# A change to a kernel

A Trainium2 kernel in Tile for eight cores. Each change is traced through the code before it is run; then its result is given, and at the end why.

## The inputs

From the reference program:

~~~python
D_MODEL = 1024
BATCH = 1
SEQ = 1024
DEPTH = 1
GRID_W = 64
CTX_LEN = 256
N_FOURIER_GROUPS = 4
FOURIER_GROUP_W = 128
FOURIER_W = N_FOURIER_GROUPS * FOURIER_GROUP_W
N_HEADS = 8
QK_NOPE = 64
QK_ROPE = 32
HEAD_QK = QK_NOPE + QK_ROPE
V_DIM = 64
Q_LORA = 256
KV_LORA = 128
MLA_W = N_HEADS * V_DIM
N_BRANCH = 2
D_FF = 4 * D_MODEL
D_IN = FOURIER_W + Q_LORA + KV_LORA + QK_ROPE + N_BRANCH * D_MODEL
ROPE_THETA = 10000.0
Q_BLOCK = 128
EPS = 1e-6
kernel_name = "hybrid_fourier_mla_dit_block"
_drawn_inputs = setup_float32
def setup_float32(seed: int = 0) -> dict:
    key = jax.random.key(0)
    ks = jax.random.split(key, 24)
    D, L = D_MODEL, DEPTH
    def w(k, shape, fan_in, mult=1.0):
        return jax.random.normal(k, shape, jnp.float32) * (mult * fan_in ** -0.5)
    def gain(k, shape):
        return 1.0 + 0.05 * jax.random.normal(k, shape, jnp.float32)
    return {
        "x": jax.random.normal(ks[0], (BATCH, SEQ, D), jnp.float32),
        "c": jax.random.normal(ks[1], (BATCH, D), jnp.float32),
        "ctx": jax.random.normal(ks[2], (BATCH, CTX_LEN, D), jnp.float32),
        "c_ctx": jax.random.normal(ks[3], (D,), jnp.float32),
        "ada_w": w(ks[4], (L, D, 6 * D), D, 0.5),
        "ada_b": 0.02 * jax.random.normal(ks[5], (L, 6 * D), jnp.float32),
        "norm1_g": gain(ks[6], (L, D)),
        "norm2_g": gain(ks[7], (L, D)),
        "w_in": w(ks[8], (L, D, D_IN), D),
        "b_gate": 0.02 * jax.random.normal(ks[9], (L, N_BRANCH * D), jnp.float32),
        "w_fourier": w(ks[10], (L, FOURIER_W, D), FOURIER_W),
        "q_norm_g": gain(ks[11], (L, Q_LORA)),
        "w_qb": w(ks[12], (L, Q_LORA, N_HEADS * HEAD_QK), Q_LORA),
        "kv_norm_g": gain(ks[13], (L, KV_LORA)),
        "w_kvb": w(ks[14], (L, KV_LORA, N_HEADS * (QK_NOPE + V_DIM)), KV_LORA),
        "q_gain": gain(ks[15], (L, HEAD_QK)),
        "k_gain": gain(ks[16], (L, HEAD_QK)),
        "w_mla_o": w(ks[17], (L, MLA_W, D), MLA_W),
        "w_out": w(ks[18], (L, D, D), D),
        "w_up": w(ks[19], (L, D, D_FF), D),
        "w_down": w(ks[20], (L, D_FF, D), D_FF),
    }
def setup_float32(seed=0):
    import zlib
    import numpy as np
    out = dict(_drawn_inputs(seed))
    spreads = {}
    factors = {'ctx': 8.0,
     'c_ctx': 6.662,
     'norm1_g': 7.972,
     'b_gate': 23.109,
     'q_norm_g': 8.0,
     'w_qb': 3.945,
     'kv_norm_g': 8.0,
     'q_gain': 8.0,
     'k_gain': 8.0,
     'norm2_g': 4.965}
    for name, (base, spread) in spreads.items():
        noise = np.random.default_rng([zlib.crc32(name.encode()), seed]).standard_normal(out[name].shape)
        drawn = base * np.exp(spread * noise) if base else spread * noise
        out[name] = __import__('jax').numpy.asarray(drawn.astype(out[name].dtype))
    for name, factor in factors.items():
        out[name] = (out[name] * factor).astype(out[name].dtype)
    return out
def setup_inputs():
    return {k: jnp.asarray(v).astype(jnp.bfloat16) for k, v in setup_float32(0).items()}
~~~

## The kernel

This version passes the check below. Parts that the changes do not touch are left out, as marked.

~~~python
import numpy as np
import ml_dtypes
import concourse.bass as bass
from concourse import mybir
BF = mybir.dt.bfloat16
F32 = mybir.dt.float32
F16 = mybir.dt.float16
ACTF = mybir.ActivationFunctionType
ALU = mybir.AluOpType
AX = mybir.AxisListType
CORES = ("core_a", "core_b", "hbm")
KB = 1024
def input_shard_spec():
    return {
        "x": (None, CORES, None),
        "ctx": (None, CORES, None),
        "c": (None, CORES),
        "c_ctx": (CORES,),
# ... lines 19 to 24 stand in the diff
    row, col = (n // 64).astype(np.float32), (n % 64).astype(np.float32)
    freqs = (10000.0 ** (-np.arange(8, dtype=np.float32) / 8)).astype(np.float32)
    ar, ac = row[:, None] * freqs[None], col[:, None] * freqs[None]
    ang = np.concatenate([ar, ar, ac, ac], axis=-1)
    return np.cos(ang).astype(np.float32), np.sin(ang).astype(np.float32)
def constants():
    cos, sin = rope_tables()
    sgn = np.array([-1.0] * 8 + [1.0] * 8 + [-1.0] * 8 + [1.0] * 8, np.float32)
    ktab = np.concatenate([cos, sin * sgn], axis=1)
    xr = np.ones((128, 16), np.float32)
    yc = np.ones((128, 64), np.float32)
    rows, cols = np.arange(16) * 64, np.arange(64)
# ... lines 37 to 53 left out
    ident = np.eye(128)
# ... lines 55 to 60 left out
    ch = np.concatenate([ident, np.cos(t2), -np.sin(t2), comb], axis=1)
# ... lines 62 to 67 left out
def _block(tc, nc, ins, outs):
# ... lines 69 to 75 left out
    PE, ACT, DVE, POOL, SP = nc.tensor, nc.scalar, nc.vector, nc.gpsimd, nc.sync
    SYNC = mybir.DependencyInfo(mybir.DependencyClass.Sync, mybir.DependencyReason.DATA)
    MUL, ADD, MAX, MIN = ALU.mult, ALU.add, ALU.max, ALU.min
    with (
        tc.sbuf_pool(name="arena", bufs=1) as arena,
        tc.sbuf_pool(name="shared", bufs=1) as shp,
        tc.sbuf_pool(name="misc", bufs=1) as mp,
        tc.psum_pool(name="ps", bufs=1) as psp,
    ):
# ... lines 85 to 94 stand in the diff
        ada2 = at([128, 4096], BF, "ada2", 64)
        w_qkv = at([128, 8, 416], BF, "w_qkv", 72)
# ... lines 97 to 105 left out
        ZT = at([128, 4, 256], F16, "ZT", 108)
# ... lines 107 to 112 left out
        table = at([128, 16, 64], F32, "table", 124)
        hT = at([128, 8, 160], F16, "hT", 128)
# ... lines 115 to 121 stand in the diff
        ya = at([128, 8, 128], BF, "ya", 145)
        yT = at([128, 8, 128], BF, "yT", 147)
        attT = at([128, 4, 128], F16, "attT", 149)
        rls = [at([128, 512], BF, f"rl{i}", 150 + i) for i in range(2)]
        oss = [at([128, 256], BF, f"os{i}", 152 + 0.5 * i) for i in range(2)]
        rs2 = at([128, 128], F32, "rs2", 153)
        h2as = [at([128, 128], F32, f"h2a{i}", 153.5 + 0.5 * i) for i in range(2)]
        oTs = [at([128, 128], BF, f"oT{i}", 154.5 + 0.25 * i) for i in range(2)]
        xf = at([128, 4096], BF, "xf", 155)
        xq = at([128, 2048], BF, "xq", 163)
        xk = at([128, 2560], BF, "xk", 167)
# ... lines 133 to 141 stand in the diff
        cb = mp.tile([128, 512], BF, name="cb")
        ident, nident, ones, sel = (cb[:, 128 * i : 128 * i + 128] for i in range(4))
# ... lines 144 to 154 left out
        def wload(out, in_, depth=3):
            d = SP.dma_start(out=out, in_=in_)
            if len(loads) >= depth:
                tc.add_manual_dep(d.ins, loads[-depth].ins.name, SYNC, reason="prefetch depth")
            loads.append(d)
# ... lines 160 to 172 left out
        eps = mp.tile([128, 4], F32, name="eps")
# ... lines 174 to 181 left out
        sc = mp.tile([32, 224], F16, name="sc")
        kT = mp.tile([97, 1280], F16, name="kT")
        qT = mp.tile([97, 1024], F16, name="qT")
# ... lines 185 to 188 left out
        DVE.memset(sc[:, 160:192], 0.0)
        DVE.memset(snk[96:128, 160:320], 0.0)
        DVE.memset(kT[96:97, :], 1.0)
# ... lines 192 to 199 stand in the diff
                inc = cc.remote_dma_broadcast_einops(dst, src, remote_sem=sem[s], repeat=pat)
                cc.wait_inc(sem[s], inc, acquire=[dst])
            POOL.dma_start(out=vecA[0:48, :], in_=rows(ins["ada_b"][0]))
            POOL.dma_start(out=vecA[48:56, :], in_=rows(ins["norm1_g"][0]))
            POOL.dma_start(out=vecs[83:84, 0:96], in_=ins["k_gain"][0:1, :])
            POOL.dma_start(out=vecs[82:83, :], in_=rows(ins["kv_norm_g"][0]))
            POOL.dma_start(out=vecs[80:82, :], in_=rows(ins["q_norm_g"][0]))
            POOL.dma_start(out=vecs[96:97, 0:96], in_=ins["q_gain"][0:1, :])
            POOL.dma_start(out=vecs[64:80, :], in_=rows(ins["b_gate"][0]))
            POOL.dma_start(out=vecs[0:8, :], in_=rows(ins["norm2_g"][0]))
# ... lines 210 to 230 left out
            for i in range(4):
                wload(ada2[:, 1024 * i : 1024 * i + 1024], ins["ada_w"][0][:, 2048 + 1024 * i : 3072 + 1024 * i])
            load_g(3)
            for i in range(4):
                wload(w_mo[:, i : i + 1, :], wm_d[:, i : i + 1, :])
            for i in range(8):
                wload(w_out[:, i : i + 1, :], wo_d[:, i : i + 1, :])
            wu_d, wd_d = kpn(ins["w_up"][0]), kpn(ins["w_down"][0])
            ce = mp.tile([128, 2], F32, name="ce")
            csl = mp.tile([128, 2], F16, name="csl")
            ACT.activation(out=ce[:], in_=csil[:], func=ACTF.Exp, scale=-1.0)
# ... lines 242 to 248 stand in the diff
            DVE.tensor_copy(out=mp1[:], in_=mps1[:, 0:32])
            gather(mp1a[:], mp1[:], 0)
            ssc = mp.tile([32, 1], F32, name="ssc")
            def rstd(out, bias, **kw):
                ACT.activation(out=out, in_=out, func=ACTF.Ln, bias=bias)
                ACT.activation(out=out, in_=out, func=ACTF.Exp, scale=-0.5)
            ACT.activation(out=junk1[:], in_=x_sb[:], func=ACTF.Square, scale=1.0 / 32.0, accum_out=ss1[:, 0:1])
            rstd(ss1[:, 0:1], eps[:, 0:1])
            ACT.activation(out=junk1[0:32, :], in_=ctx_sb[:], func=ACTF.Square, scale=1.0 / 32.0, accum_out=ssc[:])
            rstd(ssc[:], eps[0:32, 0:1])
            DVE.tensor_scalar(out=xn[:], in0=x_sb[:], scalar1=ss1[:, 0:1], scalar2=None, op0=MUL)
            warm = ps("warm", "s")
# ... lines 261 to 267 stand in the diff
            DVE.tensor_copy(out=vTA[:], in_=vpa[:, 0:56])
            xT = mp.tile([128, 8, 128], BF, name="xT")
# ... lines 270 to 276 stand in the diff
            b1 = mp.tile([128, 8, 2], F32, name="b1")
            a1 = mp.tile([128, 8, 2], F32, name="a1")
            DVE.tensor_tensor(out=a1[:], in0=m1v[:, 8:16, :], in1=vTA[:, 8:16].unsqueeze(2).broadcast_to([128, 8, 2]), op=ADD)
            DVE.scalar_tensor_tensor(out=a1[:], in0=a1[:], scalar=1.0, in1=vTA[:, 48:56].unsqueeze(2).broadcast_to([128, 8, 2]), op0=ADD, op1=MUL)
            DVE.tensor_tensor(out=b1[:], in0=m1v[:, 0:8, :], in1=vTA[:, 0:8].unsqueeze(2).broadcast_to([128, 8, 2]), op=ADD)
            for k in range(8):
# ... lines 283 to 289 stand in the diff
                PE.transpose(tpc[:, 32 * k : 32 * k + 32], ctxn[:, 128 * k : 128 * k + 128], idh[0:32, 0:32])
            for k in range(8):
                pq_mm(k)
            for k in range(8):
                ACT.activation(out=hT[:, k, 128:160], in_=tpc[:, 32 * k : 32 * k + 32], func=ACTF.Identity, scale=a1[:, k, 1:2], bias=b1[:, k, 1:2])
# ... lines 295 to 297 left out
                    DVE.tensor_copy(out=vecs[96:97, o : o + 8], in_=vecs[96:97, i : i + 8])
# ... lines 299 to 310 stand in the diff
            ACT.activation(out=junk[:, 0:128], in_=pq[:, 256:384], func=ACTF.Square, scale=float(128 ** -0.5), accum_out=ss2[:, 1:2])
            ACT.activation(out=junk[:, 0:256], in_=pq[:, 0:256], func=ACTF.Square, scale=1.0 / 16.0, accum_out=ss2[:, 0:1])
            ACT.activation(out=junk[0:32, 0:128], in_=pc[0:32, 0:128], func=ACTF.Square, scale=float(128 ** -0.5), accum_out=ss2[0:32, 2:3])
            ACT.activation(out=ss2[:], in_=ss2[:], func=ACTF.Ln, bias=eps[:, 0:1])
            ACT.activation(out=ss2[:], in_=ss2[:], func=ACTF.Exp, scale=-0.5)
            kv4 = "p (a h e) -> p a h e"
            kgs = kgp[:, 0:32].rearrange(kv4, a=2, h=2)
            kgd = kgb[:, 32:64].rearrange(kv4, a=2, h=2)
            DVE.tensor_copy(out=kgb[:, 0:32], in_=kgp[:, 0:32])
# ... lines 320 to 342 left out
            ACT.copy(out=snk[0:96, 160:320], in_=tk[0:96, 160:320])
            DVE.tensor_scalar(out=snk[:, 0:160], in0=tk[:, 0:160], scalar1=vT[:, 82:83], scalar2=None, op0=MUL)
            gather(gk, snk[:], 1)
# ... lines 346 to 348 left out
            for k in range(2):
                DVE.tensor_scalar(out=snq[:, 128 * k : 128 * k + 128], in0=tq[:, 128 * k : 128 * k + 128], scalar1=vT[:, 80 + k : 81 + k], scalar2=None, op0=MUL)
            gather(gq, snq[:], 2)
            pf = ps("pf", "s")
            for k in range(8):
# ... lines 354 to 360 stand in the diff
            nb = mp.tile([128, 16], F32, name="nb")
            gates = mp.tile([128, 16, 128], BF, name="gates")
            DVE.tensor_scalar(out=nb[:], in0=vT[:, 64:80], scalar1=-1.0, scalar2=None, op0=MUL)
            def gate_units(c, pg, o):
                def unit(j):
                    for k in range(8):
                        PE.matmul(
                            pg[:, o + 128 * j : o + 128 * j + 128],
                            lhsT=w_g[c][:, k, 128 * j : 128 * j + 128],
                            rhs=hT[:, k, 0:128],
                            start=(k == 0),
                            stop=(k == 7),
                        )
                return [lambda j=j: unit(j) for j in range(4)]
            def gate_copy(c, pg, o):
                DVE.tensor_copy(out=gt[c][:], in_=pg[:, o : o + 512].rearrange("p (j t) -> p j t", j=4))
            def gate_exp(c, pg=None, o=0):
                for j in range(4):
# ... lines 379 to 386 stand in the diff
                dst = wq[:, kk, 96:128].rearrange(kv4, a=2, h=2)
                DVE.tensor_copy(out=dst[:, :, 0, :], in_=src[:, :, 1, :])
                DVE.tensor_copy(out=dst[:, :, 1, :], in_=src[:, :, 0, :])
            DVE.tensor_tensor(out=vT[0:64, 96:97], in0=vT[0:64, 96:97], in1=vT[0:64, 83:84], op=MUL)
            qx = mp.tile([128, 16], F32, name="qx")
            DVE.tensor_scalar(out=qx[:], in0=qtab[:, 0:16], scalar1=vT[:, 96:97], scalar2=1.0 / 16.0, op0=MUL, op1=MUL)
            POOL.tensor_tensor(
                out=table[:],
                in0=qx[:].unsqueeze(2).broadcast_to([128, 16, 64]),
                in1=qtab[:, 16:80].unsqueeze(1).broadcast_to([128, 16, 64]),
                op=MUL,
# ... lines 398 to 400 left out
            def k_views(ch):
                if ch < 2:
# ... lines 403 to 416 stand in the diff
                DVE.tensor_tensor(out=sqs[ch][64:96, 0:n].rearrange("p (r t) -> p r t", r=r), in0=krw, in1=krw, op=MUL)
# ... lines 418 to 433 stand in the diff
                    PE.matmul(pv_[:, 64 * i : 64 * i + 64], lhsT=lhs, rhs=wkv[:, 64:128], start=True, stop=True)
# ... lines 435 to 448 stand in the diff
            def q_rs(ch):
                ACT.activation(out=rsT[ch][:], in_=lnT[ch][:], func=ACTF.Exp, scale=-0.5, bias=eps[:, 3:4])
            def q_tab(ch):
                DVE.tensor_tensor(out=U[ch][:], in0=qw[ch][:, 0:512], in1=tabf[:, 512 * ch : 512 * ch + 512], op=MUL)
            def q_pu(ch):
                pu.append(ps(f"pu{ch}", "t"))
                PE.matmul(pu[ch][0:96, :], lhsT=comb, rhs=U[ch][:], start=True, stop=True)
            def q_fin(ch):
                DVE.tensor_tensor(out=qT[0:96, 512 * ch : 512 * ch + 512], in0=pu[ch][0:96, :], in1=rsT[ch][0:96, :], op=MUL)
            fy = mp.tile([128, 4, 128], F16, name="fy")
            mf = mp.tile([128, 8, 128], BF, name="mf")
            def dft_unit(pz, h, g):
                gg = 2 * h + g
# ... lines 462 to 468 stand in the diff
                    PE.matmul(py[:, 128 * g : 128 * g + 128], lhsT=C128, rhs=ZT[:, g, 0:128], start=True, stop=False)
                    PE.matmul(py[:, 128 * g : 128 * g + 128], lhsT=nS128, rhs=ZT[:, g, 128:256], start=False, stop=True)
                return py
# ... lines 472 to 657 stand in the diff
                PE.transpose(ta[:, 128 * g : 128 * g + 128], attv[:, 128 * g : 128 * g + 128], idh)
            DVE.tensor_copy(out=attT[:], in_=ta[:, 0:512].rearrange("p (g t) -> p g t", g=4))
            for h in range(2):
# ... lines 661 to 665 left out
                DVE.tensor_tensor(out=ya[:, sl, :], in0=pao[:, 0:512].rearrange("p (j t) -> p j t", j=4), in1=gates[:, 8 + 4 * h : 12 + 4 * h, :], op=MUL)
                DVE.tensor_tensor(out=yT[:, sl, :], in0=ya[:, sl, :], in1=mf[:, sl, :], op=ADD)
            md2 = mp.tile([128, 32], F32, name="md2")
            DVE.tensor_reduce(out=md2[:], in_=mp2a[:].rearrange("p r j -> p j r"), axis=AX.X, op=ADD)
            DVE.tensor_tensor(out=md2[:], in0=md2[:], in1=vTA[:, 16:48], op=ADD)
# ... lines 671 to 677 stand in the diff
                    lhsT=w_out[:, k, 128 * j : 128 * j + 128],
# ... lines 679 to 681 left out
                    skip_group_check=True,
                )
# ... lines 684 to 690 stand in the diff
                        wo_mm(j, k)
                for j in (2 * jp, 2 * jp + 1):
                    DVE.scalar_tensor_tensor(out=x2T[:, j, :], in0=pxt[jp][:, 128 * (j % 2) : 128 * (j % 2) + 128], scalar=g1[:, j : j + 1], in1=xT[:, j, :], op0=MUL, op1=ADD)
                    ACT.activation(out=x2s[:, j, :], in_=x2T[:, j, :], func=ACTF.Square)
            for j in range(8):
                PE.matmul(pss[:, 0:128], lhsT=ones, rhs=x2s[:, j, :], start=(j == 0), stop=(j == 7))
            ACT.activation(out=rs2[:], in_=pss[:, 0:128], func=ACTF.Ln, scale=1.0 / 1024.0, bias=eps[:, 0:1])
            ACT.activation(out=rs2[:], in_=rs2[:], func=ACTF.Exp, scale=-0.5)
            for j in range(8):
# ... lines 700 to 751 stand in the diff
~~~

## The check

Each version is built for the chip and then run in the instruction-level simulator with its race detector on. The run must end, and the outputs must be finite and agree with the reference within bounds. A version can fail by a data race, a semaphore race, a deadlock, NaN or inf, wrong values, a read of memory that it has not written, or a refusal by the build. The simulator fills memory that was never written with NaN and refuses most reads of bytes that still belong to an earlier tile. Tile gives a tile its slot at its first write; tiles of one tag take their slots in the order in which the code first writes them, while other ready work may be reordered; a deadlock over slots is found when the kernel is built.

## Change 1, to the kernel above

~~~diff
--- before.py
+++ after.py
@@ -19,6 +19,8 @@
         "ada_w": (None, CORES, None),
         "w_qb": (None, None, CORES),
         "w_kvb": (None, None, CORES),
+        "w_up": (None, None, CORES),
+        "w_down": (None, CORES, None),
     }
 def rope_tables():
     n = np.arange(1024)
@@ -85,10 +87,11 @@
         def at(shape, dt, name, kb):
             return arena.tile(shape, dt, name=name, offset=int(kb * KB))
         def ps(name, tag, dt=F32):
-            cols = {"s": 1024, "t": 512, "c": 512, "v": 512}[tag]
-            bufs = {"s": 2, "t": 2, "c": 1, "v": 1}[tag]
-            return psp.tile([128, cols if dt == F32 else 2 * cols], dt, name=name, tag=tag, bufs=bufs)
-        w_g = [at([128, 8, 512], BF, f"w_g{i}", 8 * i) for i in range(4)]
+            bufs = {"s": 3, "t": 2, "f": 2, "v": 1}[tag]
+            return psp.tile([128, 512 if dt == F32 else 1024], dt, name=name, tag=tag, bufs=bufs)
+        wg01 = at([128, 8192], BF, "wg01", 0)
+        w_g = [wg01[:, 4096 * i : 4096 * i + 4096].rearrange("p (k n) -> p k n", k=8) for i in range(2)]
+        w_g += [at([128, 8, 512], BF, f"w_g{i}", 8 * i) for i in (2, 3)]
         w_fo = at([128, 4, 1024], BF, "w_fo", 32)
         w_mo = at([128, 4, 1024], BF, "w_mo", 40)
         w_out = at([128, 8, 1024], BF, "w_out", 48)
@@ -115,7 +118,8 @@
         x2s = at([128, 8, 128], BF, "x2s", 128)
         h2T = at([128, 8, 128], BF, "h2T", 130.5)
         gt = [at([128, 4, 128], F32, f"gt{i}", 133 + 2 * i) for i in range(4)]
-        uT = at([128, 32, 128], BF, "uT", 133)
+        uT = at([128, 4, 1024], BF, "uT", 133)
+        x2hl = [at([128, 8, 128], BF, f"x2hl{i}", 120 + 2 * i) for i in range(2)]
         v1 = [at([128, 512], F32, f"v1_{i}", 141 + 2 * i) for i in range(2)]
         x2T = at([128, 8, 128], F32, "x2T", 141)
         Pb = [at([128, 512], F16, f"P{i}", 145 + i) for i in range(4)]
@@ -133,9 +137,15 @@
         gf = xf[:].bitcast(F16).rearrange("p (r f) -> p r f", r=8)
         gq = xq[:].bitcast(F16).rearrange("p (r f) -> p r f", r=8)
         gk = xk[:].bitcast(F16).rearrange("p (r f) -> p r f", r=8)
-        og = [v.rearrange("p (r f) -> p r f", r=8) for v in (xf[:, 0:2048], xf[:, 2048:4096], xq[:], xk[:, 0:2048])]
-        w_up = [at([128, 8, 512], BF, f"w_up{i}", 64 + 8 * i) for i in range(8)]
-        w_dn = [at([128, 32, 256], BF, f"w_dn{i}", 16 * i) for i in range(4)]
+        w_up = at([128, 8, 512], BF, "w_up", 72)
+        w_dn = at([128, 4, 1024], BF, "w_dn", 80)
+        PIECES = [[0, 1], [2, 3], [4, 5], [6], [7]]
+        q4 = [xf[:, 0:2048], xf[:, 2048:4096], xq[:], xk[:, 0:2048]]
+        H = [v.rearrange("p (r f) -> p r f", r=8) for v in q4]
+        og = [v.rearrange("p (r f) -> p r f", r=8) for v in q4[0:3] + [xk[:, 0:1024], xk[:, 1024:2048]]]
+        po = [0, 2048, 4096, 6144, 7168, 8192]
+        RB = [wg01[:, po[q] : po[q + 1]].rearrange("p (r f) -> p r f", r=8) for q in range(5)]
+        SB = [at([128, 8, 128 * len(PIECES[q])], BF, f"SB{q}", 104 + po[q] / 512) for q in range(5)]
         mp1a = shp.tile([128, 8, 32], F32, name="mp1a")
         mp2a = shp.tile([128, 8, 32], F32, name="mp2a")
         gatt = shp.tile([128, 8, 64], F16, name="gatt")
@@ -192,8 +202,8 @@
         DVE.memset(V[:, :, 64:65], 1.0)
         with tc.collective(
             replica_groups=G,
-            shared_outs=[mp1a[:], mp2a[:], gatt[:], xf[:], xq[:], xk[:]],
-            sems=10,
+            shared_outs=[mp1a[:], mp2a[:], gatt[:], xf[:], xq[:], xk[:], wg01[:]],
+            sems=20,
         ) as cc:
             sem = list(cc.sems)
             def gather(dst, src, s, pat="R p f -> S p R f"):
@@ -242,7 +252,7 @@
             DVE.tensor_scalar(out=ce[:], in0=ce[:], scalar1=1.0, scalar2=None, op0=ADD)
             DVE.reciprocal(out=ce[:], in_=ce[:])
             DVE.tensor_tensor(out=csl[:], in0=ce[:], in1=csil[:], op=MUL)
-            mps1 = ps("mps1", "c")
+            mps1 = ps("mps1", "f")
             for j in range(16):
                 PE.matmul(mps1[:, 2 * j : 2 * j + 2], lhsT=ada1[:, 128 * j : 128 * j + 128], rhs=csl[:], start=True, stop=True)
             mp1 = mp.tile([128, 32], F32, name="mp1")
@@ -261,7 +271,7 @@
             def warm_pe(n):
                 for _ in range(n):
                     PE.matmul(warm[:, 0:480], lhsT=idh, rhs=chh[:], start=True, stop=True)
-            warm_pe(3)
+            warm_pe(4)
             vTA = mp.tile([128, 56], F32, name="vTA")
             vpa = ps("vpa", "v", BF)
             PE.transpose(vpa[:, 0:56], vecA[:], ident[0:56, 0:56])
@@ -270,7 +280,7 @@
             tp = ps("tp_xn", "t", F16)
             for k in range(8):
                 PE.transpose(tp[:, 128 * k : 128 * k + 128], xn[:, 128 * k : 128 * k + 128], idh)
-            warm_pe(1)
+            warm_pe(3)
             md1 = mp.tile([128, 32], F32, name="md1")
             DVE.tensor_reduce(out=md1[:], in_=mp1a[:].rearrange("p r j -> p j r"), axis=AX.X, op=ADD)
             m1v = md1[:].rearrange("p (j v) -> p j v", v=2)
@@ -283,7 +293,7 @@
                 DVE.tensor_scalar(out=hT[:, k, 0:128], in0=tp[:, 128 * k : 128 * k + 128], scalar1=a1[:, k, 0:1], scalar2=b1[:, k, 0:1], op0=MUL, op1=ADD)
             ACT.activation(out=ctxn[:], in_=ctx_sb[:], func=ACTF.Copy, scale=ssc[:, 0:1])
             tpc = ps("tp_cn", "s", F16)
-            pq = ps("pq", "t")
+            pq = ps("pq", "s")
             def pq_mm(k):
                 PE.matmul(pq[:, 0:416], lhsT=hT[:, k, 0:128], rhs=w_qkv[:, k, :], start=(k == 0), stop=(k == 7))
             for k in range(8):
@@ -299,12 +309,12 @@
             vT = mp.tile([128, 97], F32, name="vT")
             kgb = mp.tile([128, 64], F32, name="kgb")
             ktg = mp.tile([128, 64], F32, name="ktg")
-            pc = ps("pc", "c")
+            pc = ps("pc", "t")
             for k in range(8):
                 PE.matmul(pc[0:32, 0:160], lhsT=hT[:, k, 128:160], rhs=w_qkv[:, k, 256:416], start=(k == 0), stop=(k == 7))
             vps = ps("vps", "v", BF)
             PE.transpose(vps[:, 0:97], vecs[:], ident[0:97, 0:97])
-            kgp = ps("kgp", "s")
+            kgp = ps("kgp", "f")
             PE.matmul(kgp[:, 0:32], lhsT=sel[0:97, :], rhs=vecs[:, 64:96], start=True, stop=True)
             DVE.tensor_copy(out=vT[:], in_=vps[:, 0:97])
             junk = mp.tile([128, 256], BF, name="junk")
@@ -354,7 +364,7 @@
                 PE.matmul(pf[:, 0:512], lhsT=hT[:, k, 0:128], rhs=w_f[:, k, :], start=(k == 0), stop=(k == 7))
             ACT.copy(out=snf[:], in_=pf[:, 0:512])
             gather(gf, snf[:], 3)
-            tx = ps("tp_x", "c", BF)
+            tx = ps("tp_x", "f", BF)
             for k in range(8):
                 PE.transpose(tx[:, 128 * k : 128 * k + 128], x_sb[:, 128 * k : 128 * k + 128], ident)
             ACT.copy(out=xT[:], in_=tx[:, 0:1024].rearrange("p (k t) -> p k t", k=8))
@@ -379,8 +389,9 @@
                     src = gt[c][:, j, :] if pg is None else pg[:, o + 128 * j : o + 128 * j + 128]
                     ACT.activation(out=gt[c][:, j, :], in_=src, func=ACTF.Exp, scale=-1.0, bias=nb[:, 4 * c + j : 4 * c + j + 1])
                 (POOL if c < 3 else DVE).tensor_scalar(out=gt[c][:], in0=gt[c][:], scalar1=1e18, scalar2=1.0, op0=MIN, op1=ADD)
-            def gate_fin(c):
+            def gate_ln(c):
                 ACT.activation(out=gt[c][:], in_=gt[c][:], func=ACTF.Ln)
+            def gate_sg(c):
                 ACT.activation(out=gates[:, 4 * c : 4 * c + 4, :], in_=gt[c][:], func=ACTF.Exp, scale=-1.0)
             for kk in range(2):
                 src = wq[:, kk, 64:96].rearrange(kv4, a=2, h=2)
@@ -403,14 +414,14 @@
                     r0 = 4 * ch
                     return 512, 4, gk[:, r0 : r0 + 4, 0:128], gk[64:96, r0 : r0 + 4, 160:288], gk[0:32, r0 : r0 + 4, 160:288]
                 return 256, 8, gk[:, :, 128:160], gk[64:96, :, 288:320], gk[0:32, :, 288:320]
-            kw = []
+            kw, ks = [], []
             sqs = sqT + [mp.tile([128, 256], BF, name="sqT2")]
             lnk = lnT + [v1[0]]
             rsk = rsT + [v1[1]]
             sqq = [mp.tile([128, 512], BF, name="sqq0"), sqT[0]]
             def k_mm(ch):
                 n, r, kvv, krr, krw = k_views(ch)
-                w = ps(f"kw{ch}", "s" if ch < 2 else "c")
+                w = ps(f"kw{ch}", "s")
                 kw.append(w)
                 PE.matmul(w[0:64, 0:n], lhsT=wkv[:, 0:64], rhs=kvv, start=True, stop=True)
                 PE.matmul(w[64:96, 0:n], lhsT=idh[64:96, 64:96], rhs=krr, start=True, stop=True, tile_position=(64, 64))
@@ -418,16 +429,19 @@
                 ACT.activation(out=sqs[ch][0:64, 0:n], in_=w[0:64, 0:n], func=ACTF.Square)
             def k_ss(ch):
                 n = k_views(ch)[0]
-                PE.matmul(kw[ch][0:96, n : 2 * n], lhsT=ones[0:96, 0:96], rhs=sqs[ch][0:96, 0:n], start=True, stop=True)
+                ks.append(ps(f"ks{ch}", "t") if ch < 2 else kw[ch])
+                o = 0 if ch < 2 else 256
+                ks[ch] = ks[ch][0:96, o : o + n]
+                PE.matmul(ks[ch], lhsT=ones[0:96, 0:96], rhs=sqs[ch][0:96, 0:n], start=True, stop=True)
             def k_ln(ch):
                 n = k_views(ch)[0]
-                ACT.activation(out=lnk[ch][0:96, 0:n], in_=kw[ch][0:96, n : 2 * n], func=ACTF.Ln, bias=eps[0:96, 1:2])
+                ACT.activation(out=lnk[ch][0:96, 0:n], in_=ks[ch], func=ACTF.Ln, bias=eps[0:96, 1:2])
             def k_rs(ch):
                 n = k_views(ch)[0]
                 ACT.activation(out=rsk[ch][0:96, 0:n], in_=lnk[ch][0:96, 0:n], func=ACTF.Exp, scale=-0.5, bias=eps[0:96, 2:3])
                 DVE.tensor_tensor(out=kT[0:96, 512 * ch : 512 * ch + n], in0=kw[ch][0:96, 0:n], in1=rsk[ch][0:96, 0:n], op=MUL)
             def v_mm(h):
-                pv_ = ps(f"pv_{h}", "t")
+                pv_ = ps(f"pv_{h}", "f")
                 for i in range(5):
                     kt = 5 * h + i
                     lhs = gk[:, kt, 0:128] if kt < 8 else kvc[:, 128 * (kt - 8) : 128 * (kt - 8) + 128]
@@ -435,14 +449,14 @@
                 DVE.tensor_copy(out=V[:, 5 * h : 5 * h + 5, 0:64], in_=pv_[:, 0:320].rearrange("p (k d) -> p k d", k=5))
             qw, qs, pu = [], [], []
             def q_mm(ch):
-                w = ps(f"qw{ch}", "sv"[ch])
+                w = ps(f"qw{ch}", "v")
                 qw.append(w)
-                qs.append(ps(f"qs{ch}", "t")[:, 0:512] if ch else w[:, 512:1024])
                 for kk in range(2):
                     PE.matmul(w[:, 0:512], lhsT=wq[:, kk, :], rhs=gq[:, 4 * ch : 4 * ch + 4, 128 * kk : 128 * kk + 128], start=(kk == 0), stop=(kk == 1))
             def q_sq(ch):
                 ACT.activation(out=sqq[ch][0:96, :], in_=qw[ch][0:96, 0:512], func=ACTF.Square)
             def q_ss(ch):
+                qs.append(ps(f"qs{ch}", "t")[:])
                 PE.matmul(qs[ch], lhsT=ones[0:96, :], rhs=sqq[ch][0:96, :], start=True, stop=True)
             def q_ln(ch):
                 ACT.activation(out=lnT[ch][:], in_=qs[ch], func=ACTF.Ln, bias=eps[:, 1:2])
@@ -462,7 +476,7 @@
                 for r in range(8):
                     PE.matmul(pz[:, 256 * g : 256 * g + 256], lhsT=gf[:, r, 128 * gg : 128 * gg + 128], rhs=CS[:, r, :], start=(r == 0), stop=(r == 7))
             def dft_out(pz, h):
-                ACT.copy(out=ZT[:, 2 * h : 2 * h + 2, :], in_=pz[:].rearrange("p (g t) -> p g t", g=2))
+                DVE.tensor_copy(out=ZT[:, 2 * h : 2 * h + 2, :], in_=pz[:].rearrange("p (g t) -> p g t", g=2))
             def dft2(tag):
                 py = ps("py", tag)
                 for g in range(4):
@@ -472,186 +486,195 @@
             def dft2_out(py):
                 ACT.activation(out=fy[:], in_=py[:, 0:512].rearrange("p (g t) -> p g t", g=4), func=ACTF.Copy, scale=float((1024 * 128) ** -0.5))
             DVE.tensor_copy(out=kvc[:].rearrange("p (r t) -> p r t", r=8), in_=gk[:, :, 128:160])
-            pg0 = ps("pg0", "v")
+            pg0 = ps("pg0", "f")
             g0u = gate_units(0, pg0, 0)
-            g0u[0]()
             k_mm(0)
             k_mm(1)
             k_mm(2)
+            g0u[0]()
             k_ss(0)
             k_ss(1)
             k_ln(0)
             k_ln(1)
+            g0u[1]()
+            q_mm(0)
+            q_sq(0)
             k_rs(0)
-            v_mm(0)
-            g0u[1]()
             k_ss(2)
-            q_mm(0)
+            k_rs(1)
+            q_ss(0)
+            q_tab(0)
+            q_ln(0)
+            k_ln(2)
+            q_rs(0)
+            k_rs(2)
             g0u[2]()
-            k_rs(1)
-            q_sq(0)
-            k_ln(2)
-            k_rs(2)
-            q_ss(0)
-            q_ln(0)
-            q_tab(0)
             g0u[3]()
-            gate_copy(0, pg0, 0)
             q_pu(0)
-            q_rs(0)
-            v_mm(1)
             q_mm(1)
             q_fin(0)
             q_sq(1)
+            gate_copy(0, pg0, 0)
             atts = mp.tile([128, 8, 64], F16, name="atts")
-            mx, mb = {}, {}
-            pcx = {}
-            def scores_ctx(pair):
-                pc_ = ps(f"scx{pair}", "c")
-                m = mx[pair] = mp.tile([128, 2, 2], F32, name=f"mx{pair}", tag="mx", bufs=2)
+            mx, mb, pvs = {}, {}, {}
+            def sc_ctx(pair):
+                c = ps(f"scx{pair}", "s")
+                m = mx[pair] = mp.tile([128, 2, 3], F32, name=f"mx{pair}", tag="mx", bufs=2)
                 for i in range(2):
                     qt = 2 * pair + i
-                    PE.matmul(pc_[:, 256 * i : 256 * i + 256], lhsT=qT[0:96, 128 * qt : 128 * qt + 128], rhs=kT[0:96, 1024:1280], start=True, stop=True)
-                DVE.tensor_reduce(out=m[:, 1, :], in_=pc_[:].rearrange("p (i k) -> p i k", i=2), axis=AX.X, op=MAX)
-            def scores_x(pair, i):
+                    PE.matmul(c[:, 256 * i : 256 * i + 256], lhsT=qT[0:96, 128 * qt : 128 * qt + 128], rhs=kT[0:96, 1024:1280], start=True, stop=True)
+                DVE.tensor_reduce(out=m[:, :, 2], in_=c[:].rearrange("p (i k) -> p i k", i=2), axis=AX.X, op=MAX)
+            def sc_x(pair, i, h):
                 qt = 2 * pair + i
-                s = ps(f"sc{qt}", "s")
-                for hfx in range(2):
-                    PE.matmul(s[:, 512 * hfx : 512 * hfx + 512], lhsT=qT[0:96, 128 * qt : 128 * qt + 128], rhs=kT[0:96, 512 * hfx : 512 * hfx + 512], start=True, stop=True)
-                m = mx[pair]
-                DVE.tensor_reduce(out=m[:, 0, i : i + 1], in_=s[:], axis=AX.X, op=MAX)
-                if i == 1:
-                    b = mb[pair] = mp.tile([128, 2], BF, name=f"mb{pair}", tag="mb", bufs=2)
-                    DVE.tensor_tensor(out=b[:], in0=m[:, 0, :], in1=m[:, 1, :], op=MAX)
+                t = ps(f"sc{qt}_{h}", "s")
+                PE.matmul(t[:], lhsT=qT[0:96, 128 * qt : 128 * qt + 128], rhs=kT[0:96, 512 * h : 512 * h + 512], start=True, stop=True)
+                DVE.tensor_reduce(out=mx[pair][:, i, h : h + 1], in_=t[:], axis=AX.X, op=MAX)
+            def sc_max(pair):
+                b = mb[pair] = mp.tile([128, 2], BF, name=f"mb{pair}", tag="mb", bufs=2)
+                DVE.tensor_reduce(out=b[:], in_=mx[pair][:], axis=AX.X, op=MAX)
+            def sc_part(pair, n):
+                if n == 0:
+                    sc_ctx(pair)
+                else:
+                    sc_x(pair, (n - 1) // 2, (n - 1) % 2)
+                if n == 4:
+                    sc_max(pair)
             def maxrow(pair):
                 pr = ps(f"pr{pair}", "t")
                 for i in range(2):
                     PE.matmul(pr[96:97, 128 * i : 128 * i + 128], lhsT=mb[pair][:, i : i + 1], rhs=nident, start=True, stop=True)
                 ACT.copy(out=qT[96:97, 256 * pair : 256 * pair + 256], in_=pr[96:97, 0:256])
-            pvs = {}
-            def st_exp(pair, kk):
+            def st_exp(n):
+                pair, kk = n // 5, n % 5
                 t = ps(f"st{pair}_{kk}", "t")
                 for i in range(2):
                     kt = 2 * kk + i
                     PE.matmul(t[:, 256 * i : 256 * i + 256], lhsT=kT[0:97, 128 * kt : 128 * kt + 128], rhs=qT[0:97, 256 * pair : 256 * pair + 256], start=True, stop=True)
-                ACT.activation(out=Pb[(5 * pair + kk) % 4][:], in_=t[:], func=ACTF.Exp)
-            def pv_mm(pair, kk):
+                ACT.activation(out=Pb[n % 4][:], in_=t[:], func=ACTF.Exp)
+            def pv_mm(n):
+                pair, kk = n // 5, n % 5
                 if kk == 0:
                     pvs[pair] = ps(f"pv{pair}", "v")
-                pv = pvs[pair]
-                P = Pb[(5 * pair + kk) % 4]
                 for i in range(2):
                     for j in range(2):
                         PE.matmul(
-                            pv[:, 65 * j : 65 * j + 65],
-                            lhsT=P[:, 256 * i + 128 * j : 256 * i + 128 * j + 128],
+                            pvs[pair][:, 65 * j : 65 * j + 65],
+                            lhsT=Pb[n % 4][:, 256 * i + 128 * j : 256 * i + 128 * j + 128],
                             rhs=V[:, 2 * kk + i, :],
                             start=(kk == 0 and i == 0 and j == 0),
                             stop=(kk == 4 and i == 1 and j == 1),
                             skip_group_check=True,
                         )
             def normalise(pair):
-                pvv = pvs[pair][:, 0:130].rearrange("p (j d) -> p j d", j=2)
+                pvc = mp.tile([128, 2, 65], F32, name=f"pvc{pair}", tag="pvc", bufs=2)
+                ACT.copy(out=pvc[:], in_=pvs[pair][:, 0:130].rearrange("p (j d) -> p j d", j=2))
                 rec = mp.tile([128, 2], F32, name=f"rec{pair}", tag="rec", bufs=2)
-                DVE.reciprocal(out=rec[:], in_=pvv[:, :, 64])
-                DVE.tensor_tensor(out=atts[:, 2 * pair : 2 * pair + 2, :], in0=pvv[:, :, 0:64], in1=rec[:].unsqueeze(2).broadcast_to([128, 2, 64]), op=MUL)
-            def values(pair, fill):
-                nxt = pair + 2
-                st_exp(pair, 0)
-                st_exp(pair, 1)
-                if nxt < 4:
-                    scores_ctx(nxt)
-                st_exp(pair, 2)
-                pv_mm(pair, 0)
-                st_exp(pair, 3)
-                pv_mm(pair, 1)
-                if nxt < 4:
-                    scores_x(nxt, 0)
-                st_exp(pair, 4)
-                pv_mm(pair, 2)
-                for f in fill[0:1]:
-                    f()
-                pv_mm(pair, 3)
-                if nxt < 4:
-                    scores_x(nxt, 1)
-                pv_mm(pair, 4)
-                for f in fill[1:]:
-                    f()
+                DVE.reciprocal(out=rec[:], in_=pvc[:, :, 64])
+                DVE.tensor_tensor(out=atts[:, 2 * pair : 2 * pair + 2, :], in0=pvc[:, :, 0:64], in1=rec[:].unsqueeze(2).broadcast_to([128, 2, 64]), op=MUL)
             mp2 = mp.tile([128, 32], F32, name="mp2")
+            bank = {}
             def mod2_mm():
-                mps2 = ps("mps2", "c")
+                bank["m2"] = ps("mps2", "f")
                 for j in range(32):
-                    PE.matmul(mps2[:, j : j + 1], lhsT=ada2[:, 128 * j : 128 * j + 128], rhs=csl[:, 0:1], start=True, stop=True)
-                DVE.tensor_copy(out=mp2[:], in_=mps2[:, 0:32])
+                    PE.matmul(bank["m2"][:, j : j + 1], lhsT=ada2[:, 128 * j : 128 * j + 128], rhs=csl[:, 0:1], start=True, stop=True)
+            def mod2_out():
+                DVE.tensor_copy(out=mp2[:], in_=bank["m2"][:, 0:32])
                 gather(mp2a[:], mp2[:], 4)
-            scores_ctx(0)
-            scores_x(0, 0)
+            def g_unit(c, j):
+                if j == 0:
+                    bank[c] = ps(f"pg{c}", "f")
+                gate_units(c, bank[c], 0)[j]()
+            def z_unit(h, g):
+                if g == 0:
+                    bank["z", h] = ps(f"pz{h}", "f")
+                dft_unit(bank["z", h], h, g)
+            def py_unit():
+                bank["y"] = dft2("f")
+            def pfo_unit(h, half):
+                if half == 0:
+                    bank["fo", h] = ps(f"pfo{h}", "f")
+                for j in (2 * half, 2 * half + 1):
+                    for g in range(4):
+                        PE.matmul(bank["fo", h][:, 128 * j : 128 * j + 128], lhsT=w_fo[:, g, 512 * h + 128 * j : 512 * h + 128 * j + 128], rhs=fy[:, g, :], start=(g == 0), stop=(g == 3))
+            def mf_out(h):
+                DVE.tensor_tensor(out=mf[:, 4 * h : 4 * h + 4, :], in0=bank["fo", h][:].rearrange("p (j t) -> p j t", j=4), in1=gates[:, 4 * h : 4 * h + 4, :], op=MUL)
+            def g_fill(c):
+                f = [(lambda j=j: g_unit(c, j), []) for j in range(3)]
+                return f + [(lambda: g_unit(c, 3), [lambda: gate_exp(c, bank[c], 0)], [None, lambda: gate_ln(c), lambda: gate_sg(c)])]
+            def z_fill(h):
+                return [(lambda: z_unit(h, 0), []), (lambda: z_unit(h, 1), [lambda: dft_out(bank["z", h], h)])]
+            fill = g_fill(1) + z_fill(0) + z_fill(1)
+            fill += g_fill(2)[0:2] + [(py_unit, [lambda: dft2_out(bank["y"])])] + g_fill(2)[2:4]
+            fill += [(mod2_mm, [mod2_out])] + g_fill(3)
+            for h in range(2):
+                fill += [(lambda h=h: pfo_unit(h, 0), []), (lambda h=h: pfo_unit(h, 1), [lambda h=h: mf_out(h)])]
+            posts = [lambda: gate_exp(0), None, lambda: gate_ln(0), lambda: gate_sg(0)]
+            drains = []
+            def fill_drain():
+                while drains:
+                    drains.pop(0)()
+            def fill_pe(n):
+                for _ in range(n):
+                    fill_drain()
+                    if fill:
+                        f, d, *p = fill.pop(0)
+                        f()
+                        drains.extend(d)
+                        if p:
+                            posts.extend(p[0])
+            def fill_post():
+                if posts:
+                    p = posts.pop(0)
+                    if p is not None:
+                        p()
+            for n in range(3):
+                sc_part(0, n)
             q_ss(1)
             q_ln(1)
             q_rs(1)
+            v_mm(0)
+            for n in range(3, 5):
+                sc_part(0, n)
             q_tab(1)
-            scores_x(0, 1)
-            pg1 = ps("pg1", "t")
-            g1u = gate_units(1, pg1, 0)
-            g1u[0]()
+            fill_post()
+            fill_pe(1)
             q_pu(1)
-            g1u[1]()
+            sc_part(1, 0)
+            sc_part(1, 1)
+            fill_pe(1)
+            maxrow(0)
+            v_mm(1)
+            sc_part(1, 2)
             q_fin(1)
-            scores_ctx(1)
-            scores_x(1, 0)
-            g1u[2]()
-            g1u[3]()
-            gate_exp(1, pg1, 0)
-            maxrow(0)
-            scores_x(1, 1)
-            pz0 = ps("pz0", "v")
-            dft_unit(pz0, 0, 0)
-            dft_unit(pz0, 0, 1)
-            dft_out(pz0, 0)
-            values(0, [])
-            normalise(0)
-            maxrow(1)
-            gate_exp(0)
-            values(1, [])
-            normalise(1)
-            maxrow(2)
-            gate_fin(1)
-            gate_fin(0)
-            pg2 = ps("pg2", "s")
-            g2u = gate_units(2, pg2, 0)
-            pg3 = ps("pg3", "s")
-            g3u = gate_units(3, pg3, 0)
-            pz1 = ps("pz1", "c")
-            g2u[0]()
-            values(2, [lambda: dft_unit(pz1, 1, 0), lambda: dft_unit(pz1, 1, 1)])
-            normalise(2)
-            maxrow(3)
-            g2u[1]()
-            g2u[2]()
-            g2u[3]()
-            dft_out(pz1, 1)
-            gate_exp(2, pg2, 0)
-            values(3, [g3u[0], g3u[1]])
-            mod2_mm()
-            normalise(3)
+            st_exp(0)
+            st_exp(1)
+            sc_part(1, 3)
+            fill_pe(1)
+            sc_part(1, 4)
+            for n in range(20):
+                pair, kk = n // 5, n % 5
+                if kk == 2 and pair < 3:
+                    maxrow(pair + 1)
+                if n + 2 < 20:
+                    st_exp(n + 2)
+                if pair + 2 < 4:
+                    sc_part(pair + 2, kk)
+                fill_pe(1)
+                pv_mm(n)
+                if kk == 4:
+                    normalise(pair)
+                if n > 0:
+                    fill_post()
             inc = cc.remote_dma_broadcast_einops(gatt[:], atts[:], remote_sem=sem[5], rearrange="R p S f -> S p R f")
             cc.wait_inc(sem[5], inc, acquire=[gatt[:]])
-            for c in [1, 2, 3, 0, 4, 5, 6, 7]:
-                for i in range(4):
-                    wload(w_up[c][:, 2 * i : 2 * i + 2, :], wu_d[:, 2 * i : 2 * i + 2, 512 * c : 512 * c + 512])
-            g3u[2]()
-            g3u[3]()
-            py = dft2("t")
-            dft2_out(py)
-            gate_exp(3, pg3, 0)
-            gate_fin(2)
-            gate_fin(3)
-            for h in range(2):
-                pfo = ps(f"pfo{h}", "cv"[h])
-                for j in range(4):
-                    for g in range(4):
-                        PE.matmul(pfo[:, 128 * j : 128 * j + 128], lhsT=w_fo[:, g, 512 * h + 128 * j : 512 * h + 128 * j + 128], rhs=fy[:, g, :], start=(g == 0), stop=(g == 3))
-                DVE.tensor_tensor(out=mf[:, 4 * h : 4 * h + 4, :], in0=pfo[:].rearrange("p (j t) -> p j t", j=4), in1=gates[:, 4 * h : 4 * h + 4, :], op=MUL)
+            while fill or posts or drains:
+                fill_pe(1)
+                fill_post()
+                fill_post()
+            for i in range(4):
+                wload(w_up[:, 2 * i : 2 * i + 2, :], wu_d[:, 2 * i : 2 * i + 2, :])
+            for i in range(4):
+                wload(w_dn[:, i : i + 1, :], wd_d[:, i : i + 1, :])
             ta = ps("ta", "t", F16)
             attv = gatt[:].rearrange("p h d -> p (h d)")
             for g in range(4):
@@ -671,7 +694,7 @@
             g1, b2, g2 = md2[:, 0:8], md2[:, 8:16], md2[:, 24:32]
             a2 = mp.tile([128, 8], F32, name="a2")
             DVE.scalar_tensor_tensor(out=a2[:], in0=md2[:, 16:24], scalar=1.0, in1=vT[:, 0:8], op0=ADD, op1=MUL)
-            pxt = [ps(f"px{i}", "sscv"[i]) for i in range(4)]
+            pxt = [ps(f"px{i}", "sssv"[i]) for i in range(4)]
             def wo_mm(j, k):
                 PE.matmul(
                     pxt[j // 2][:, 128 * (j % 2) : 128 * (j % 2) + 128],
@@ -684,7 +707,7 @@
             for k in range(4):
                 for j in range(8):
                     wo_mm(j, k)
-            pss = ps("pss", "t")
+            pss = ps("pss", "f")
             for jp in range(4):
                 for j in (2 * jp, 2 * jp + 1):
                     for k in range(4, 8):
@@ -700,52 +723,54 @@
                 h2a = h2as[j % 2]
                 DVE.scalar_tensor_tensor(out=h2a[:], in0=x2T[:, j, :], scalar=a2[:, j : j + 1], in1=rs2[:], op0=MUL, op1=MUL)
                 ACT.activation(out=h2T[:, j, :], in_=h2a[:], func=ACTF.Identity, bias=b2[:, j : j + 1])
-            for q in range(4):
-                for i in range(8):
-                    wload(w_dn[q][:, 4 * i : 4 * i + 4, :], wd_d[:, 4 * i : 4 * i + 4, 256 * q : 256 * q + 256])
-            for i, c in enumerate([1, 2, 3, 0, 4, 5, 6, 7]):
-                pu = ps(f"pup{i}", "t")
-                for a in range(32):
-                    f, k = (a % 4, a // 4) if i == 0 else (a // 8, a % 8)
-                    PE.matmul(
-                        pu[:, 128 * f : 128 * f + 128],
-                        lhsT=w_up[c][:, k, 128 * f : 128 * f + 128],
-                        rhs=h2T[:, k, :],
-                        start=(a == 0 if i == 0 else k == 0),
-                        stop=(a == 31 if i == 0 else k == 7),
-                        skip_group_check=(i == 0),
-                    )
-                rl = rls[i % 2]
-                ACT.activation(out=rl[:], in_=pu[:], func=ACTF.Relu)
-                rl3 = rl[:].rearrange("p (f t) -> p f t", f=4)
-                DVE.tensor_tensor(out=uT[:, 4 * c : 4 * c + 4, :], in0=rl3, in1=rl3, op=MUL)
+                if j % 2 == 1:
+                    gather(H[j // 2], h2T[:, j - 1 : j + 1, :].rearrange("p j t -> p (j t)"), 6 + j // 2)
+            POOL.tensor_copy(out=x2hl[0][:], in_=x2T[:])
+            POOL.tensor_tensor(out=x2hl[1][:], in0=x2T[:], in1=x2hl[0][:], op=ALU.subtract)
+            acc = [ps(f"up{i}", "sssttvff"[i]) for i in range(8)]
+            for i in range(4):
+                for idx in range(8):
+                    h, f = idx // 4, idx % 4
+                    for kk in range(2):
+                        PE.matmul(
+                            acc[idx][:],
+                            lhsT=w_up[:, 2 * i + kk, 128 * f : 128 * f + 128],
+                            rhs=H[i][:, 4 * h : 4 * h + 4, 128 * kk : 128 * kk + 128],
+                            start=(i == 0 and kk == 0),
+                            stop=(i == 3 and kk == 1),
+                        )
+                    if i == 3:
+                        rl = rls[idx % 2]
+                        ACT.activation(out=rl[:], in_=acc[idx][:], func=ACTF.Relu)
+                        DVE.tensor_tensor(out=uT[:, f, 512 * h : 512 * h + 512], in0=rl[:], in1=rl[:], op=MUL)
+            def down(q):
+                for jj, j in enumerate(PIECES[q]):
+                    for h in range(2):
+                        pd = ps(f"pd{j}_{h}", "s")
+                        for f in range(4):
+                            PE.matmul(pd[:], lhsT=w_dn[:, f, 128 * j : 128 * j + 128], rhs=uT[:, f, 512 * h : 512 * h + 512], start=(f == 0), stop=(f == 3))
+                        dst = SB[q][:, 4 * h : 4 * h + 4, 128 * jj : 128 * jj + 128]
+                        src = pd[:].rearrange("p (r t) -> p r t", r=4)
+                        if h == 0:
+                            ACT.activation(out=dst, in_=src, func=ACTF.Copy, scale=g2[:, j : j + 1])
+                        else:
+                            DVE.tensor_scalar(out=dst, in0=src, scalar1=g2[:, j : j + 1], scalar2=None, op0=MUL)
+                inc = cc.remote_dma_broadcast_einops(RB[q], SB[q][:], remote_sem=sem[10 + q], rearrange="R p S f -> S p R f")
+                cc.wait_inc(sem[10 + q], inc, acquire=[RB[q]])
             out_v = outs[0][0].rearrange("(r p) d -> p r d", p=128)
-            pend = []
-            def flush():
-                q = pend.pop(0)
-                for jj in range(2):
-                    to = ps(f"to{q}{jj}", "t", BF)
-                    PE.transpose(to[:, 0:128], oTs[jj][:], ident)
-                    ACT.copy(out=oss[q % 2][:, 128 * jj : 128 * jj + 128], in_=to[:, 0:128])
-                gather(og[q], oss[q % 2][:], 6 + q)
-                SP.dma_start(out=out_v[:, :, 256 * q : 256 * q + 256], in_=og[q])
-            for q in range(4):
-                pd = ps(f"pd{q}", "s")
-                for k in range(32):
-                    if k == 8 and pend:
-                        flush()
-                    for jj in range(2):
-                        PE.matmul(
-                            pd[:, 128 * jj : 128 * jj + 128],
-                            lhsT=w_dn[q][:, k, 128 * jj : 128 * jj + 128],
-                            rhs=uT[:, k, :],
-                            start=(k == 0 and jj == 0),
-                            stop=(k == 31 and jj == 1),
-                            skip_group_check=True,
-                        )
-                for jj in range(2):
-                    j = 2 * q + jj
-                    DVE.scalar_tensor_tensor(out=oTs[jj][:], in0=pd[:, 128 * jj : 128 * jj + 128], scalar=g2[:, j : j + 1], in1=x2T[:, j, :], op0=MUL, op1=ADD)
-                pend.append(q)
-                if q == 3:
-                    flush()
+            def total(q):
+                w = 128 * len(PIECES[q])
+                t = ps(f"po{q}", "t")
+                for jj, j in enumerate(PIECES[q]):
+                    srcs = [x2hl[0][:, j, :], x2hl[1][:, j, :]] + [RB[q][:, r, 128 * jj : 128 * jj + 128] for r in range(8)]
+                    for i, src in enumerate(srcs):
+                        PE.matmul(t[:, 128 * jj : 128 * jj + 128], lhsT=src, rhs=ident, start=(i == 0), stop=(i == 9))
+                ACT.copy(out=oss[q % 2][:, 0:w], in_=t[:, 0:w])
+                gather(og[q], oss[q % 2][:, 0:w], 15 + q)
+                SP.dma_start(out=out_v[:, :, 128 * PIECES[q][0] : 128 * PIECES[q][0] + w], in_=og[q])
+            for q in range(5):
+                down(q)
+                if q in (1, 2, 3):
+                    total(q - 1)
+            total(3)
+            total(4)
~~~

### Trace

1. Hunks in order.
   - Sharding: `w_up` by columns, `w_down` by rows.
   - `ps`: tags s3, t2, f2, v1, one bank each. `wg01` replaces `w_g0` and `w_g1`.
   - `uT` is [128,4,1024]. `x2hl`, `w_up` at 72, `w_dn` at 80, `H`, `og`, `RB` and `SB` are laid out anew.
   - `wg01` joins `shared_outs`; `sems=20`.
   - Tags change for `mps1`, `pq`, `pc`, `kgp`, `tx`, `kw`, `ks`, `pv_`, `qw`, `qs`. `gate_fin` is split. `dft_out` moves to DVE.
   - The attention schedule becomes a `fill`/`drains`/`posts` list.
   - The MLP becomes: gather of h2T (sems 6-9), sharded up, down with all-to-all (10-14), `total` with gather (15-19).

2. Banks and shapes. 3+2+2+1 = 8 banks of 2 KiB, which is all of PSUM. An F32 tile is 512 columns and a 2-byte tile is 1024. `tp_xn` uses 1024 F16, `tx` 1024 BF and `warm` 480 F32, so all fit. `ks[2]` is `kw[2][0:96, 256:512]`. Its `start=True` clears the bank's written-bits, but the group in columns 0:256 has already stopped and is only read afterwards, so nothing is lost.

3. Arena. SB0-SB4 start at 104, 108, 112, 116 and 118 and end at 120. `x2hl` fills 120-124. `w_up` is 8 KiB at 72-80 and `w_dn` 8 KiB at 80-88. `uT` is 8 KiB at 133-141, over `gt`. These ranges lay under the old `w_up` tiles, or `uT`, so no address in 64-128 is newly taken. `ZT` at 108 is last read in `dft2`, emitted before SB1's first write in `down(1)`. `RB` cuts `wg01` at 0, 2048, 4096, 6144, 7168, 8192, which match 8x256 three times and 8x128 twice.

4. Do slots of tag f deadlock? From `pg0` to `pss`, first writes run `pg0`, `pv_0`, `pg1`, `pv_1`, `pz0`, `pz1`, `pg2`, `py`, `mps2`, `pg3`, `pfo0`, `pfo1`, `pss`. `gate_copy(0, pg0, 0)` precedes `v_mm(0)`, and `v_mm` copies out at once. Three units pop before the loop, so trip n runs unit n+3. At n=1 `fill_drain` emits `gate_exp(1, ...)` before `pz0` opens; at n=3 `dft_out(0)` precedes `pz1`; at n=5 `dft_out(1)` precedes `pg2`. At n=7 `py` opens beside `pg2` and is drained at n=8; `pg2` drains at n=10 before `mod2_mm`. Never are more than two open.

5. Tag t: `ks0`, `ks1`, `qs0` (after `k_ln(0)`), `pu0` (after `k_ln(1)`), `qs1` (after `q_ln(0)`), `pu1` (after `q_fin(0)`), `pr0` (after `q_ln(1)`), then `st0_0` after `q_fin(1)`. Tag v: `qw0` is last read by `q_tab(0)` before `q_mm(1)`; `qw1` by `q_tab(1)` before `pv_mm(0)`; each `pv` is copied in `normalise` before the next. Tag s: `kw0`-`kw2` take three slots, and all three `k_rs` are emitted before `sc_ctx(0)`. The orders hold.

6. Is anything read before it is written in trace order? `posts` starts as exp0, None, ln0, sg0. exp0 is popped before the loop; n=2 gives ln0 and n=3 sg0. n=0 appends None, ln1, sg1, which run at n=4, 5, 6, after exp1 at n=1. exp2 drains at n=10 and `gate_ln(2)` follows in that same trip's `fill_post`. exp3 drains at n=15, ln3 follows, sg3 is n=16. `mf_out(0)` drains at n=17 and `mf_out(1)` at n=19, after sg0 and sg1. `dft2_out` is n=8 and `pfo` starts at n=15. All writes come first.

7. Attention. `maxrow(1)` is at n=2, and pair 1's first `st_exp(5)` at n=3; `maxrow(2)` at n=7 precedes `st_exp(10)` at n=8, with `sc_max(2)` at n=4; `maxrow(3)` at n=12 follows `sc_max(3)` at n=9. `Pb[(n+2)%4]` was last read by `pv_mm(n-2)`. `mx2` reuses `mx0`'s slot after `sc_max(0)`. `lnT[0]` and `rsT[0]` are overwritten by q after `k_rs(0)`. `sc_max` reduces [128,2,3] into a BF16 output; this is a maximum, which sums nothing, with the same rounding as the former `tensor_tensor`. The Trainium skill does not say whether a builder check objects.

8. Can a peer's h2T land in `xf` while this core still reads `gf`? A peer's h2T needs `md2`, hence every core's `mp2a`. Here `mps2` needs a slot of tag f after `py` was first written, and `py` needs `ZT`, thus every dft matmul. `xq` and `xk` are consumed before `atts`, which `gatt` carries to the peer. So these writes are ordered.

9. Can `RB` land in `wg01` while `w_g[0]` or `w_g[1]` is being read? A sender's `down` needs `uT`, which needs `H[0..3]` from all eight cores. Each h2T needs `gates` through `mf` and `yT`, so that receiver's gate matmuls have finished. Likewise `og[q]` over `H`: `total(q)` needs `RB[q]` from all cores, and each sent it after its `uT` was complete, so every `H` read had ended. Semaphores 0-5, 6-9, 10-14 and 15-19 are each used once, within 20.

10. MLP arithmetic. Each shard gives `wu_d` [128,8,512] and `wd_d` [128,4,1024]. `2 * i + kk` runs 0..7 and matches `H[i]`'s 128-wide halves. `acc` takes all eight banks, one group per bank, and `pxt`, `pss` and the t tiles have been read by then. Partials are scaled by `g2`, stored as BF16 and sent by the pattern already used for `atts`. In `total`, ten matmuls against `ident` transpose and sum in fp32: two for the hi/lo split of x2T and eight partials. The two column groups of a bank run one after the other, so the second `start` harms no open sum.

11. Engines. `x2hl` on POOL reads and writes SBUF only, so the rule that GpSimd cannot touch PSUM is kept. `dft_out` on DVE and `normalise` on ACT each read one PSUM operand. Tags of `tk`, `tq` and `pao` stand in lines left out; no fault can be drawn from them.

12. No fault follows from the printed lines. The riskiest access is the peers' write of `RB` into `wg01`; `rhs=H[i][:, 4 * h : 4 * h + 4, ...]`, needing every core's h2T, closes it. Remaining doubt is the BF16 reduce output and the unseen tags. The forecast is a pass.

Verdict before the run: it passes the check (chance of passing: 77 in 100).

### Result

The version passed the check.

## Why change 1 passed

A near version deadlocked:

~~~text
concourse.bass_interp.DeadlockException: Deadlock detected!
Tile pz1_734 (needed by I-735, InstMatmult from kernel.py::477) is waiting for a slot of tag 'f' of pool 'ps' (bufs=2); all of that tag's slots are held by pg1_595, pz0_690.
If the tiles on a line above must be live at the same time, raise bufs= for their tag or give some of them another tag.
Core 0, ins I-736, InstMatmult from kernel.py::477 deadlocked waiting for instruction I-735, InstMatmult from kernel.py::477 to start in instruction I-736
Core 0, ins I-737, InstMatmult from kernel.py::477 deadlocked waiting for instruction I-736, InstMatmult from kernel.py::477 to start in instruction I-737
[cut]
~~~

From that version to this one:

~~~diff
--- before.py
+++ after.py
@@ -601,5 +601,5 @@
             def g_fill(c):
                 f = [(lambda j=j: g_unit(c, j), []) for j in range(3)]
-                return f + [(lambda: g_unit(c, 3), [lambda: gate_exp(c, bank[c], 0), None, lambda: gate_ln(c), lambda: gate_sg(c)])]
+                return f + [(lambda: g_unit(c, 3), [lambda: gate_exp(c, bank[c], 0)], [None, lambda: gate_ln(c), lambda: gate_sg(c)])]
             def z_fill(h):
                 return [(lambda: z_unit(h, 0), []), (lambda: z_unit(h, 1), [lambda: dft_out(bank["z", h], h)])]
@@ -610,10 +610,17 @@
                 fill += [(lambda h=h: pfo_unit(h, 0), []), (lambda h=h: pfo_unit(h, 1), [lambda h=h: mf_out(h)])]
             posts = [lambda: gate_exp(0), None, lambda: gate_ln(0), lambda: gate_sg(0)]
+            drains = []
+            def fill_drain():
+                while drains:
+                    drains.pop(0)()
             def fill_pe(n):
                 for _ in range(n):
+                    fill_drain()
                     if fill:
-                        f, p = fill.pop(0)
+                        f, d, *p = fill.pop(0)
                         f()
-                        posts.extend(p)
+                        drains.extend(d)
+                        if p:
+                            posts.extend(p[0])
             def fill_post():
                 if posts:
@@ -661,5 +668,5 @@
             inc = cc.remote_dma_broadcast_einops(gatt[:], atts[:], remote_sem=sem[5], rearrange="R p S f -> S p R f")
             cc.wait_inc(sem[5], inc, acquire=[gatt[:]])
-            while fill or posts:
+            while fill or posts or drains:
                 fill_pe(1)
                 fill_post()
~~~

The tightest place is tag `f`, which has two banks. `pz1` opens in the third fill call after `pg1`'s last unit, so at least one of `pg1` and `pz0` must have been read out by then.

In the passing version `fill_pe` calls `fill_drain()` before the next unit. The unit sent at n=0 leaves `gate_exp(1, ...)` in `drains`, emitted at n=1 before `pz0` opens. `dft_out` of `pz0` is drained at n=3, before `pz1`. At most two tiles of `f` are open at once.

The near version put those evacuations on `posts`, with one entry taken per `fill_post`. After the early `gate_exp(0)`, `None`, `gate_ln(0)` and `gate_sg(0)` still stood ahead. n=1 took `None` and n=2 took `gate_ln(0)`, so at n=3, when `pz1` was first written, neither `gate_exp(1, ...)` nor `dft_out` of `pz0` had been emitted. The message names exactly this: `pz1_734` waiting, slots held by `pg1_595, pz0_690`. That later work could not overtake on its engines is likely, not printed.

The deciding rule, from the message and the stated tile rule, is that a tag's readers must be able to run before the first write that needs their slot. The deadlock was found in the build, so no program reached a chip.

The trace in hindsight. The forecast was right. Step 4 decided it, and its counts hold on recount: three units before the loop, unit n+3 on trip n, exp1 drained at n=1, `dft_out` at n=3 and n=5. Step 6's post order also holds.

Step 8 is false at "`py` needs `ZT`, thus every dft matmul", as support for py's first write: that matmul reads only `ZT[:, g, 0:128]` with g=0. The conclusion stands because `pg2` and `py` together need both `f` slots, so `pz0` and `pz1` must have been read out first.

The result settles step 7's doubt about the BF16 maximum and step 11's unseen tags (`tk`, `tq`, `pao`), both of which rested on lines or rules not printed.

To carry over. When PSUM work is spread over deferred queues, run the queue by hand and check that each tile's evacuation is emitted before the first write of the tile that needs its slot of that tag; a shared one-per-trip queue can delay it past that point.
